# A change to a kernel

A Trainium2 kernel in Tile. Each change is traced through the code before it is run; then its result is given, and at the end why.

## The inputs

From the reference program:

~~~python
D_MODEL = 1024
BATCH = 1
SEQ = 512
DEPTH = 1
N_HEADS = 8
HEAD_DIM = 64
V_DIM = 2 * HEAD_DIM
QK_WIDTH = N_HEADS * 2 * HEAD_DIM
ATTN_WIDTH = N_HEADS * V_DIM
LRU_WIDTH = D_MODEL
LRU_BLOCKS = 8
LRU_BLOCK = LRU_WIDTH // LRU_BLOCKS
CONV_WIDTH = 4
LRU_C = 8.0
D_FF = 4 * D_MODEL
N_BUCKETS = 32
MAX_DISTANCE = 128
Q_BLOCK = 128
EPS = 1e-6
IN_WIDTH = 3 * QK_WIDTH // 2 * 0 + QK_WIDTH + QK_WIDTH + ATTN_WIDTH + 2 * LRU_WIDTH + 2 * D_MODEL
kernel_name = 'hybrid_diffattn_rglru_gated_block'
_drawn_inputs = setup_inputs
def setup_inputs(seed: int = 0) -> dict:
    key = jax.random.key(seed)
    ks = jax.random.split(key, 24)
    f32 = jnp.float32
    nrm = lambda k, shape, scale: jax.random.normal(k, shape, f32) * scale
    gain = lambda k, shape: 1.0 + 0.05 * jax.random.normal(k, shape, f32)
    x = jax.random.normal(ks[0], (BATCH, SEQ, D_MODEL), f32)
    u = jax.random.uniform(ks[15], (DEPTH, LRU_WIDTH), f32, minval=0.9, maxval=0.999)
    a0 = u ** (1.0 / LRU_C)
    lru_lambda = jnp.log(a0) - jnp.log1p(-a0)
    return {
        'x': x,
        'norm_mix_g': gain(ks[1], (DEPTH, D_MODEL)),
        'w_in': nrm(ks[2], (DEPTH, D_MODEL, IN_WIDTH), D_MODEL ** -0.5),
        'q_norm_g': gain(ks[3], (DEPTH, HEAD_DIM)),
        'k_norm_g': gain(ks[4], (DEPTH, HEAD_DIM)),
        'lambda_q1': nrm(ks[5], (DEPTH, HEAD_DIM), 0.1),
        'lambda_k1': nrm(ks[6], (DEPTH, HEAD_DIM), 0.1),
        'lambda_q2': nrm(ks[7], (DEPTH, HEAD_DIM), 0.1),
        'lambda_k2': nrm(ks[8], (DEPTH, HEAD_DIM), 0.1),
        'subln_g': gain(ks[9], (DEPTH, V_DIM)),
        'conv_w': nrm(ks[10], (DEPTH, CONV_WIDTH, LRU_WIDTH), CONV_WIDTH ** -0.5),
        'conv_b': nrm(ks[11], (DEPTH, LRU_WIDTH), 0.02),
        'w_rg_a': nrm(ks[12], (DEPTH, LRU_BLOCKS, LRU_BLOCK, LRU_BLOCK), LRU_BLOCK ** -0.5),
        'b_rg_a': nrm(ks[13], (DEPTH, LRU_BLOCKS, LRU_BLOCK), 0.02),
        'w_rg_x': nrm(ks[14], (DEPTH, LRU_BLOCKS, LRU_BLOCK, LRU_BLOCK), LRU_BLOCK ** -0.5),
        'b_rg_x': nrm(ks[16], (DEPTH, LRU_BLOCKS, LRU_BLOCK), 0.02),
        'lru_lambda': lru_lambda,
        'w_proj_attn': nrm(ks[17], (DEPTH, ATTN_WIDTH, D_MODEL), ATTN_WIDTH ** -0.5),
        'w_proj_rnn': nrm(ks[18], (DEPTH, LRU_WIDTH, D_MODEL), LRU_WIDTH ** -0.5),
        'w_out': nrm(ks[19], (DEPTH, D_MODEL, D_MODEL), D_MODEL ** -0.5),
        'norm_mlp_g': gain(ks[20], (DEPTH, D_MODEL)),
        'w_up': nrm(ks[21], (DEPTH, D_MODEL, D_FF), D_MODEL ** -0.5),
        'w_down': nrm(ks[22], (DEPTH, D_FF, D_MODEL), D_FF ** -0.5),
        'rel_bias': nrm(ks[23], (N_BUCKETS, N_HEADS), 0.5),
    }
def setup_inputs(seed=0):
    import zlib
    import numpy as np
    out = dict(_drawn_inputs(seed))
    spreads = {}
    factors = {'k_norm_g': 2.701, 'lambda_q1': 64.0, 'lambda_k2': 3.396, 'b_rg_a': 64.0, 'b_rg_x': 39.255}
    for name, (base, spread) in spreads.items():
        noise = np.random.default_rng([zlib.crc32(name.encode()), seed]).standard_normal(out[name].shape)
        drawn = base * np.exp(spread * noise) if base else spread * noise
        out[name] = __import__('jax').numpy.asarray(drawn.astype(out[name].dtype))
    for name, factor in factors.items():
        out[name] = (out[name] * factor).astype(out[name].dtype)
    return out
~~~

## The kernel

This version passes the check below. Lines that stand in the diff are not repeated here, as marked.

~~~python
import math
from contextlib import ExitStack
import numpy as np
import concourse.bass as bass
import concourse.tile as tile
from concourse import mybir
from concourse.masks import make_identity
from concourse._compat import with_exitstack
F32 = mybir.dt.float32
F32R = mybir.dt.float32r
I32 = mybir.dt.int32
AF = mybir.ActivationFunctionType
ALU = mybir.AluOpType
AX = mybir.AxisListType
P = 128
S = 512
DM = 1024
NT = S // P
KT = DM // P
NH = 8
DFF = 4096
EPS = 1e-6
LAMBDA_INIT = 0.8 - 0.6 * math.exp(0.0)
NBUCKET = 32
TW = 640
MASKED = -1e30
C_CW, C_CB, C_BA, C_BX, C_LM, C_QG, C_KG, C_SG = 0, 32, 40, 48, 56, 64, 65, 66
NSM = 67
@with_exitstack
def tile_block(ctx: ExitStack, tc: tile.TileContext, x, w_in, w_rga, w_rgx, w_pa, w_pr, w_o,
               w_up, w_dn, rel_bias, smalls, lamv, g_mix, g_mlp, onehot, out):
    nc = tc.nc
    cp = ctx.enter_context(tc.tile_pool(name="cp", bufs=1))
    dp = ctx.enter_context(tc.tile_pool(name="dp", bufs=1, space=bass.MemoryType.DRAM))
# ... lines 35 to 44 stand in the diff
            raw = wp.tile([P, a, b], F32, tag="wraw", name="wraw")
            nc.sync.dma_start(raw, src)
            hi = wp.tile([P, a, b], F32R, tag="whi", name="whi")
            A.copy(hi, raw)
            lo = wp.tile([P, a, b], F32R, tag="wlo", name="wlo")
            V.tensor_tensor(out=lo, in0=raw, in1=hi.bitcast(F32), op=ALU.subtract)
        return hi, lo
    def wcols(w, k0, c0):
        return wload(w[k0 * P:(k0 + 4) * P, c0:c0 + 256].rearrange("(k p) c -> p k c", p=P), 4, 256)
    def wrows(w, k0, c0):
        return wload(w[k0 * P:(k0 + 2) * P, c0:c0 + 512].rearrange("(k p) c -> p k c", p=P), 2, 512)
    def mm3(o, l, r, first, last):
        T.matmul(o, l[0], r[0], start=first, stop=False)
        T.matmul(o, l[0], r[1], start=False, stop=False)
        T.matmul(o, l[1], r[0], start=False, stop=last)
    def split(hi, lo, src, scale=None):
        if scale is None:
            A.copy(hi, src)
            V.tensor_tensor(out=lo, in0=src, in1=hi.bitcast(F32), op=ALU.subtract)
# ... lines 64 to 71 stand in the diff
                kk = 4 * u + k
                r = acts(kk)
# ... lines 74 to 80 stand in the diff
    G.memset(ones, 1.0)
    mhalf = cp.tile([P, 16], F32, name="mhalf")
    G.memset(mhalf, -0.5)
    def rstd_of(dst, ss, n, width):
        t = sm.tile([P, width], F32, tag="ms", name="ms")
# ... lines 86 to 98 stand in the diff
            d = [z[:, 4 * g:4 * g + 4, t * P:(t + 1) * P] for z in dst]
            split(d[0], d[1], pv)
    smt = cp.tile([P, NSM], F32, name="smt")
    with tc.tile_pool(name="p1", bufs=1) as p1:
        gb = p1.tile([P, DM], F32, name="gb")
        xs = []
        for t in range(NT):
            xt = p1.tile([P, DM], F32, tag="x", name="x", bufs=4)
            nc.sync.dma_start(xt, x[t * P:(t + 1) * P, :])
            xs.append(xt)
            if t == 0:
                G.dma_start(gb, g_mix.broadcast_to([P, DM]))
                G.dma_start(smt, smalls)
        for t in range(NT):
# ... lines 113 to 119 stand in the diff
        ts = slice(t * P, (t + 1) * P)
        return hT[0][:, k, ts], hT[1][:, k, ts]
    qg = cp.tile([P, 1], F32, name="qg")
    V.tensor_scalar(out=qg, in0=smt[:, C_QG:C_QG + 1], scalar1=0.125, scalar2=None, op0=ALU.mult)
    kg = smt[:, C_KG:C_KG + 1]
    sg = cp.tile([P, 1], F32, name="sg")
    V.tensor_scalar(out=sg, in0=smt[:, C_SG:C_SG + 1], scalar1=1.0 - LAMBDA_INIT, scalar2=None, op0=ALU.mult)
    hb = cp.tile([P, 16], F32, name="hb")
    V.tensor_scalar(out=hb, in0=smt[:, C_BA:C_BA + 16], scalar1=0.5, scalar2=None, op0=ALU.mult)
    lneg = cp.tile([P, 1], F32, name="lneg")
    sp = cp.tile([P, 3, KT], F32, name="sp")
    with tc.tile_pool(name="p2", bufs=1) as p2:
        lt = p2.tile([P, 2, 2, 64], F32, name="lt")
        G.dma_start(lt, lamv.rearrange("(o a b c) -> o a b c", o=1, a=2, b=2).broadcast_to([P, 2, 2, 64]))
        pr = p2.tile([P, 2, 64], F32, name="pr")
        V.tensor_tensor(out=pr, in0=lt[:, :, 0, :], in1=lt[:, :, 1, :], op=ALU.mult)
        ls = p2.tile([P, 2], F32, name="ls")
        V.tensor_reduce(out=ls, in_=pr, axis=AX.X, op=ALU.add)
        le = p2.tile([P, 2], F32, name="le")
        A.activation(le, ls, AF.Exp)
        V.scalar_tensor_tensor(out=lneg, in0=le[:, 1:2], scalar=-LAMBDA_INIT, in1=le[:, 0:1], op0=ALU.add, op1=ALU.subtract)
        lam = smt[:, C_LM:C_LM + KT]
        def t8(n):
            return p2.tile([P, KT], F32, name=n, tag=n)
        ab, e, den, s, s2, po, tmp, mx = (t8(n) for n in ("ab", "e", "den", "s", "s2", "po", "tmp", "mx"))
        A.activation(ab, lam, AF.Abs)
        A.activation(e, ab, AF.Exp, scale=-1.0)
        V.tensor_scalar(out=den, in0=e, scalar1=2.0, scalar2=None, op0=ALU.add)
        V.reciprocal(tmp, den)
        V.tensor_tensor(out=s, in0=e, in1=tmp, op=ALU.mult)
        V.tensor_tensor(out=s2, in0=s, in1=s, op=ALU.mult)
        V.memset(po, 1.0 / 17.0)
        for j in range(7, -1, -1):
            V.tensor_tensor(out=tmp, in0=po, in1=s2, op=ALU.mult)
            V.tensor_scalar(out=po, in0=tmp, scalar1=1.0 / (2 * j + 1), scalar2=None, op0=ALU.add)
        V.tensor_tensor(out=tmp, in0=po, in1=s, op=ALU.mult)
        V.tensor_scalar(out=mx, in0=lam, scalar1=-1.0, scalar2=0.0, op0=ALU.mult, op1=ALU.max)
        V.scalar_tensor_tensor(out=den, in0=tmp, scalar=2.0, in1=mx, op0=ALU.mult, op1=ALU.add)
        V.tensor_scalar(out=sp[:, 0, :], in0=den, scalar1=-4.0, scalar2=None, op0=ALU.mult)
        V.tensor_scalar(out=sp[:, 1, :], in0=den, scalar1=2.0, scalar2=None, op0=ALU.mult)
        oh = p2.tile([64, TW], F32, name="oh")
        G.dma_start(oh, onehot)
        rb = p2.tile([64, 32], F32, name="rb")
        G.memset(rb, 0.0)
        G.memset(rb[32:33, :], MASKED)
        G.dma_start(rb[0:NBUCKET, 0:NH], rel_bias)
        tb = p2.tile([32, TW], F32, name="tb")
        for c0, n in ((0, 512), (512, 128)):
            ps = psum("at")
            T.matmul(ps[:32, :n], rb, oh[:, c0:c0 + n], start=True, stop=True)
            V.tensor_copy(tb[:, c0:c0 + n], ps[:32, :n])
        tdram = dp.tile([NH, TW], F32, name="tdram")
        nc.sync.dma_start(tdram, tb[:NH, :])
        trep = dp.tile([NH, P * TW], F32, name="trep")
        nc.sync.dma_start(trep.rearrange("h (r y) -> h r y", r=P), tdram.rearrange("h (o y) -> h o y", o=1).broadcast_to([NH, P, TW]))
    rdram = dp.tile([NH, S], F32, name="rdram")
    es_act = ExitStack()
# ... lines 177 to 291 stand in the diff
            for a, (x0, y0) in enumerate(((0, 0), (0, 1), (1, 0))):
# ... lines 293 to 390 stand in the diff
    h2T = [fin.tile([P, KT, S], F32R, tag=f"h2T{j}", name=f"h2T{j}") for j in range(2)]
    x2, ss2 = [], []
    for t in range(NT):
        xt = fin.tile([P, DM], F32, tag="x2", name="x2", bufs=4)
# ... lines 395 to 404 stand in the diff
            mm3(ps[t], (mT[k][0][:, ts], mT[k][1][:, ts]), (u[0][:, k % 2, :], u[1][:, k % 2, :]), k == 0, k == KT - 1)
        if half == 0:
# ... lines 407 to 439 stand in the diff
                q = fin.tile([P, S], F32, tag="rsq", name="rsq", bufs=2)
                A.activation(q, r, AF.Square)
                f = 2 * j + c
                if f < 8:
                    u = fin.tile([P, 2, S], F32R, tag="up", name="up", bufs=11)
# ... lines 445 to 468 stand in the diff
    nf = np.maximum(n, 1).astype(np.float32)
    large = 16 + (np.log(nf / np.float32(16)) / np.float32(math.log(8.0)) * np.float32(16)).astype(np.int32)
    b = np.where(n < 16, n, np.minimum(large, NBUCKET - 1))
    oh = np.zeros((64, TW), np.float32)
    for y in range(TW):
        oh[b[y] if d[y] >= 0 else NBUCKET, y] = 1.0
    return oh
def kernel(**inputs):
    import concourse.bacc as _bacc
    from concourse.bass_utils import run_bass_kernel_spmd as _run
    g = {k: np.asarray(v) for k, v in inputs.items()}
    pt = lambda a: a.reshape(-1, KT, P).transpose(2, 0, 1).reshape(P, -1)
    smalls = np.concatenate([
        pt(g["conv_w"][0]), pt(g["conv_b"]), pt(g["b_rg_a"].reshape(1, DM)), pt(g["b_rg_x"].reshape(1, DM)), pt(g["lru_lambda"]),
        np.tile(g["q_norm_g"][0], 2).reshape(P, 1), np.tile(g["k_norm_g"][0], 2).reshape(P, 1), g["subln_g"][0].reshape(P, 1)], axis=1)
    lamv = np.concatenate([g["lambda_q1"][0], g["lambda_k1"][0], g["lambda_q2"][0], g["lambda_k2"][0]])
    ins = dict(x=g["x"][0], w_in=g["w_in"][0], w_rga=g["w_rg_a"][0], w_rgx=g["w_rg_x"][0], w_pa=g["w_proj_attn"][0],
               w_pr=g["w_proj_rnn"][0], w_o=g["w_out"][0], w_up=g["w_up"][0], w_dn=g["w_down"][0], rel_bias=g["rel_bias"],
               smalls=smalls, lamv=lamv, g_mix=g["norm_mix_g"], g_mlp=g["norm_mlp_g"], onehot=_onehot())
    nc = _bacc.Bacc("TRN2", target_bir_lowering=False, num_devices=1)
    arrays, args = {}, []
    for name, a in ins.items():
        a = np.ascontiguousarray(a)
        arrays[f"in_{name}_dram"] = a
        args.append(nc.dram_tensor(f"in_{name}_dram", a.shape, mybir.dt.from_np(a.dtype), kind="ExternalInput").ap())
    args.append(nc.dram_tensor("out_0_dram", (S, DM), F32, kind="ExternalOutput").ap())
    with tile.TileContext(nc) as tc:
        tile_block(tc, *args)
    r = _run(nc, [arrays], core_ids=[0])
    return r.results[0]["out_0_dram"].reshape(1, S, DM)
~~~

## The check

Each version is built for the chip and then run in the instruction-level simulator with its race detector on. The run must end, and the outputs must be finite and agree with the reference within bounds. A version can fail by a data race, a semaphore race, a deadlock, NaN or inf, wrong values, a read of memory that it has not written, or a refusal by the build. The simulator fills memory that was never written with NaN and refuses most reads of bytes that still belong to an earlier tile. Tile gives a tile its slot at its first write; tiles of one tag take their slots in the order in which the code first writes them, while other ready work may be reordered; a deadlock over slots is found when the kernel is built.

## Change 1, to the kernel above

~~~diff
--- before.py
+++ after.py
@@ -35,10 +35,15 @@
     wp = ctx.enter_context(tc.tile_pool(name="wp", bufs=3))
     hp = ctx.enter_context(tc.tile_pool(name="hp", bufs=1))
     sm = ctx.enter_context(tc.tile_pool(name="sm", bufs=4))
-    pp = ctx.enter_context(tc.tile_pool(name="pp", bufs=4, space=bass.MemoryType.PSUM))
+    es_ps = ExitStack()
+    def psum_pool(name):
+        es_ps.close()
+        return es_ps.enter_context(tc.tile_pool(name=name, bufs=1, space=bass.MemoryType.PSUM, reuse_waits="tile"))
+    pp = psum_pool("ppa")
+    nb = {"acc": 3, "at": 5}
     V, A, G, T = nc.vector, nc.scalar, nc.gpsimd, nc.tensor
     def psum(tag):
-        return pp.tile([P, 512], F32, tag=tag, name=tag)
+        return pp.tile([P, 512], F32, tag=tag, name=tag, bufs=nb[tag])
     WOFF = 400
     def wload(src, a, b):
         with tc.high_priority(offset=WOFF):
@@ -64,8 +69,8 @@
         else:
             A.activation(hi, src, AF.Copy, scale=scale)
             V.scalar_tensor_tensor(out=lo, in0=src, scalar=scale, in1=hi.bitcast(F32), op0=ALU.mult, op1=ALU.subtract)
-    def cols_proj(w, c0, acts, tag="acc"):
-        ps = [psum(tag), psum(tag)]
+    def cols_proj(w, c0, acts, done):
+        ps = [psum("acc"), psum("acc")]
         for u in range(2):
             hi, lo = wcols(w, 4 * u, c0)
             for k in range(4):
@@ -74,7 +79,22 @@
                 for c in range(2):
                     cs = slice(c * P, (c + 1) * P)
                     mm3(ps[c], (hi[:, k, cs], lo[:, k, cs]), r, kk == 0, kk == KT - 1)
-        return ps
+                if kk == KT - 1:
+                    done(ps)
+                yield 1.3
+    def run(g):
+        for _ in g:
+            pass
+    def weave(main, filler):
+        for want in main:
+            while want > 0:
+                got = next(filler, None)
+                if got is None:
+                    break
+                want -= got
+    def chain(*gs):
+        for g in gs:
+            yield from g
     ident = cp.tile([P, P], F32, name="ident")
     make_identity(nc, ident)
     ones = cp.tile([P, 1], F32, name="ones")
@@ -86,13 +106,15 @@
         V.tensor_scalar(out=t, in0=ss, scalar1=1.0 / n, scalar2=EPS, op0=ALU.mult, op1=ALU.add)
         G.tensor_tensor(out=dst, in0=t, in1=mhalf[:, :width], op=ALU.pow)
     hT = [hp.tile([P, KT, S], F32R, tag=f"hT{j}", name=f"hT{j}") for j in range(2)]
-    def norm_T(xt, ss, gb, t, dst, pool):
+    def norm_a(xt, ss, gb, pool):
         rs = sm.tile([P, 1], F32, tag="rs1", name="rs1")
         rstd_of(rs, ss, DM, 1)
         xn = pool.tile([P, DM], F32, tag="xn", name="xn", bufs=2)
         V.scalar_tensor_tensor(out=xn, in0=xt, scalar=rs, in1=gb, op0=ALU.mult, op1=ALU.mult)
+        return xn
+    def norm_b(xn, t, dst, tag):
         for g in range(2):
-            ps = psum("at")
+            ps = psum(tag)
             for b in range(4):
                 T.transpose(out=ps[:, b * P:(b + 1) * P], in_=xn[:, (4 * g + b) * P:(4 * g + b + 1) * P], identity=ident)
             pv = ps.rearrange("p (b q) -> p b q", b=4)
@@ -113,7 +135,7 @@
             ss = sm.tile([P, 1], F32, tag="ss1", name="ss1")
             sq = p1.tile([P, DM], F32, tag="sq", name="sq")
             A.activation(sq, xs[t], AF.Square, accum_out=ss)
-            norm_T(xs[t], ss, gb, t, hT, p1)
+            norm_b(norm_a(xs[t], ss, gb, p1), t, hT, "at")
     def h_act(k):
         return hT[0][:, k, :], hT[1][:, k, :]
     def h_tok(k, t):
@@ -177,115 +199,77 @@
     actp = es_act.enter_context(tc.tile_pool(name="actp", bufs=16, side="right", reuse_waits="tile"))
     es_at = ExitStack()
     wk = es_at.enter_context(tc.tile_pool(name="wk", bufs=1, reuse_waits="tile"))
-    qp = wk
     toep = []
     for h in range(NH):
         th_ = wk.tile([P, S], F32, tag=f"toep{h}", name=f"toep{h}")
         t0 = trep[h:h + 1, :]
         G.dma_start(th_, bass.AP(tensor=t0.tensor, offset=t0.offset + 127, ap=[[TW - 1, P], [1, S]]))
         toep.append(th_)
+    PT = []
+    for half in range(2):
+        PT.append([wk.tile([P, 2 + 2 * half, 256], F32R, name=f"pt{half}{z}", tag=f"pt{half}{z}") for z in range(2)])
+        for z in range(2):
+            G.memset(PT[half][z][:, 1 + 2 * half, 0:P].bitcast(F32), 0.0)
     def unit(name, dt=F32R):
         return actp.tile([P, 2, S], dt, tag="unit", name=name)
-    R, aT = [None] * KT, [None] * NH
+    R, aT, mT = [None] * KT, [None] * NH, [None] * KT
+    tgr, tga = [None] * KT, [None] * KT
     OQ, OK_, OV, OX, OG, OGA, OGR = (j * DM for j in range(7))
-    def rnn_chunk(j, rp):
-        def w2(name, dt=F32, bufs=1):
-            return rp.tile([P, S], dt, tag=name, name=name, bufs=bufs)
-        graw = rp.tile([P, 2, 2, P], F32, tag="graw", name="graw")
-        for z, wsrc in enumerate((w_rga, w_rgx)):
-            nc.sync.dma_start(graw[:, z], wsrc[2 * j:2 * j + 2].rearrange("n e f -> e n f"))
-        gw = [rp.tile([P, 2, 2, P], F32R, tag=f"gw{z}", name=f"gw{z}") for z in range(2)]
-        split(gw[0], gw[1], graw)
-        px = cols_proj(w_in, OX + 256 * j, h_act)
-        pg = cols_proj(w_in, OG + 256 * j, h_act)
-        for c in range(2):
-            t = 2 * j + c
-            p = px[c]
-            xc = w2("xc", bufs=2)
-            cw = lambda tap: smt[:, C_CW + 8 * tap + t:C_CW + 8 * tap + t + 1]
-            A.activation(xc, p, AF.Identity, scale=cw(3), bias=smt[:, C_CB + t:C_CB + t + 1])
-            for tap in range(3):
-                sh = 3 - tap
-                V.scalar_tensor_tensor(out=xc[:, sh:], in0=p[:, :S - sh], scalar=cw(tap), in1=xc[:, sh:], op0=ALU.mult, op1=ALU.add)
-            xh, xl = w2("xh", F32R), w2("xl", F32R)
-            split(xh, xl, xc)
-            th = []
-            for z in range(2):
-                ps = psum("at")
-                mm3(ps, (gw[0][:, z, c, :], gw[1][:, z, c, :]), (xh, xl), True, True)
-                tt = w2(f"tt{z}", bufs=2)
-                A.activation(tt, ps, AF.Tanh, scale=0.5, bias=hb[:, 8 * z + t:8 * z + t + 1])
-                th.append(tt)
-            w, ti = th
-            ae = w2("ae")
-            A.activation(ae, w, AF.Exp, scale=sp[:, 0, t:t + 1], bias=sp[:, 0, t:t + 1])
-            A.activation(w, w, AF.Tanh, scale=sp[:, 1, t:t + 1], bias=sp[:, 1, t:t + 1])
-            V.scalar_tensor_tensor(out=w, in0=ae, scalar=1.0, in1=w, op0=ALU.add, op1=ALU.mult)
-            V.scalar_tensor_tensor(out=ae, in0=w, scalar=2.0, in1=w, op0=ALU.subtract, op1=ALU.mult)
-            A.activation(ae, ae, AF.Sqrt, scale=-0.25)
-            V.tensor_scalar(out=w, in0=w, scalar1=-1.0, scalar2=1.0, op0=ALU.mult, op1=ALU.add)
-            V.scalar_tensor_tensor(out=xc, in0=ti, scalar=1.0, in1=xc, op0=ALU.add, op1=ALU.mult)
-            V.tensor_tensor(out=xc, in0=xc, in1=ae, op=ALU.mult)
-            V.tensor_tensor_scan(out=ae, data0=w, data1=xc, initial=0.0, op0=ALU.mult, op1=ALU.add)
-            g = pg[c]
-            c1 = math.sqrt(2.0 / math.pi)
-            q = w2("q", bufs=2)
-            A.activation(q, g, AF.Square)
-            V.tensor_scalar(out=q, in0=q, scalar1=0.044715 * c1, scalar2=c1, op0=ALU.mult, op1=ALU.add)
-            V.tensor_tensor(out=q, in0=g, in1=q, op=ALU.mult)
-            A.activation(q, q, AF.Tanh)
-            V.scalar_tensor_tensor(out=q, in0=q, scalar=1.0, in1=g, op0=ALU.add, op1=ALU.mult)
-            V.scalar_tensor_tensor(out=q, in0=q, scalar=0.5, in1=ae, op0=ALU.mult, op1=ALU.mult)
-            R[t] = rp.tile([P, 2, S], F32R, tag="R", name="R", bufs=8)
-            split(R[t][:, 0, :], R[t][:, 1, :], q)
-    def qkv_pair(j):
-        def proj(o):
+    def qkv_pair(j, qk, v):
+        def proj(o, bank):
             ws = [wcols(w_in, 4 * u, o + 256 * j) for u in range(2)]
-            bank = [psum("acc") for _ in range(2)]
             for t in range(NT):
+                if t % 2 == 0:
+                    bank.append(psum("acc"))
                 b = bank[t // 2][:, 256 * (t % 2):256 * (t % 2) + 256]
                 for k in range(KT):
                     w = ws[k // 4]
                     mm3(b, h_tok(k, t), (w[0][:, k % 4, :], w[1][:, k % 4, :]), k == 0, k == KT - 1)
-            return bank
-        qk = {}
-        for qi, o, gsc in ((0, OQ, qg), (1, OK_, kg)):
-            bank = proj(o)
-            qn = []
-            for b in bank:
-                n = wk.tile([P, S], F32, tag="qn", name="qn", bufs=4)
-                nv = n.rearrange("p (g d) -> p g d", g=8)
-                A.activation(n, b, AF.Square)
-                ss = sm.tile([P, 8], F32, tag="ss8", name="ss8")
-                V.tensor_reduce(out=ss, in_=nv, axis=AX.X, op=ALU.add)
-                rs = sm.tile([P, 8], F32, tag="rs8", name="rs8")
-                rstd_of(rs, ss, 64, 8)
-                V.tensor_tensor(out=nv, in0=b.rearrange("p (g d) -> p g d", g=8),
-                                in1=rs.rearrange("p (g o) -> p g o", o=1).broadcast_to([P, 8, 64]), op=ALU.mult)
-                qn.append(n)
-            for hh in range(2):
-                ps = psum("at")
-                for t in range(NT):
-                    c0 = 256 * (t % 2) + P * hh
-                    T.transpose(out=ps[:, t * P:(t + 1) * P], in_=qn[t // 2][:, c0:c0 + P], identity=ident)
-                d = unit("qkT")
-                split(d[:, 0, :], d[:, 1, :], ps, gsc)
-                qk[hh, qi] = d
-        vb = proj(OV)
-        v = []
-        for t2 in range(2):
-            vt = wk.tile([P, 2, 2, 256], F32R, tag="v", name="v", bufs=3)
-            split(vt[:, 0], vt[:, 1], vb[t2].rearrange("p (t c) -> p t c", t=2))
-            v.append(vt)
-        return qk, v
-    def head(h, qk, v):
-        def w2(name, bufs=1):
-            return wk.tile([P, S], F32, tag=name, name=name, bufs=bufs)
-        hh = h % 2
-        T_h = toep[h]
-        qT, kT = qk[hh, 0], qk[hh, 1]
-        av = psum("at")
-        for i in range(NT):
+                yield 2.6
+        def normed(b, qn):
+            n = wk.tile([P, S], F32, tag="qn", name="qn", bufs=4)
+            nv = n.rearrange("p (g d) -> p g d", g=8)
+            A.activation(n, b, AF.Square)
+            ss = sm.tile([P, 8], F32, tag="ss8", name="ss8")
+            V.tensor_reduce(out=ss, in_=nv, axis=AX.X, op=ALU.add)
+            rs = sm.tile([P, 8], F32, tag="rs8", name="rs8")
+            rstd_of(rs, ss, 64, 8)
+            V.tensor_tensor(out=nv, in0=b.rearrange("p (g d) -> p g d", g=8),
+                            in1=rs.rearrange("p (g o) -> p g o", o=1).broadcast_to([P, 8, 64]), op=ALU.mult)
+            qn.append(n)
+        def turn(qi, qn, gsc, hh):
+            ps = psum("at")
+            for t in range(NT):
+                c0 = 256 * (t % 2) + P * hh
+                T.transpose(out=ps[:, t * P:(t + 1) * P], in_=qn[t // 2][:, c0:c0 + P], identity=ident)
+            d = unit("qkT")
+            split(d[:, 0, :], d[:, 1, :], ps, gsc)
+            qk[hh, qi] = d
+        banks = {o: [] for o in (OQ, OK_, OV)}
+        qn = {o: [] for o in (OQ, OK_)}
+        pend = []
+        for o, qi, gsc in ((OQ, 0, qg), (OK_, 1, kg), (OV, None, None)):
+            for t, cost in enumerate(proj(o, banks[o])):
+                if t % 2 == 1:
+                    b = banks[o][t // 2]
+                    if o != OV:
+                        normed(b, qn[o])
+                    else:
+                        vt = wk.tile([P, 2, 2, 256], F32R, tag="v", name="v", bufs=4)
+                        split(vt[:, 0], vt[:, 1], b.rearrange("p (t c) -> p t c", t=2))
+                        v.append(vt)
+                if pend and t >= 2:
+                    turn(*pend.pop(0))
+                    cost += 0.45
+                yield cost
+            if o != OV:
+                pend = [(qi, qn[o], gsc, 0), (qi, qn[o], gsc, 1)]
+    def attn_pair(j, qk, v, pad):
+        st = {}
+        todo = []
+        def logits(s):
+            hh, i = s // NT, s % NT
+            qT, kT = qk[hh, 0], qk[hh, 1]
             n = P * (i + 1)
             N = max(256, n)
             lg = [psum("at"), psum("at")]
@@ -293,98 +277,227 @@
                 for c in range(2):
                     r = slice(64 * c, 64 * c + 64)
                     T.matmul(lg[c][:, :N], qT[r, x0, i * P:(i + 1) * P], kT[r, y0, :N], start=a == 0, stop=a == 2)
+            st[s] = lg
+        def soft_a(s):
+            hh, i = s // NT, s % NT
+            n = P * (i + 1)
+            lg = st[s]
             mx = sm.tile([P, 2], F32, tag="mx", name="mx")
-            pe = [w2("pe", 4), w2("pe", 4)]
-            for c in range(2):
-                V.tensor_tensor_reduce(out=pe[c][:, :n], in0=lg[c][:, :n], in1=T_h[:, 384 - P * i:512], scale=1.0, scalar=-3e38,
-                                       op0=ALU.add, op1=ALU.max, accum_out=mx[:, c:c + 1])
+            pe = [wk.tile([P, S], F32, tag="pe", name="pe", bufs=6) for _ in range(2)]
+            for c in range(2):
+                V.tensor_tensor_reduce(out=pe[c][:, :n], in0=lg[c][:, :n], in1=toep[2 * j + hh][:, 384 - P * i:512], scale=1.0,
+                                       scalar=-3e38, op0=ALU.add, op1=ALU.max, accum_out=mx[:, c:c + 1])
             nm = sm.tile([P, 2], F32, tag="nm", name="nm")
             V.tensor_scalar(out=nm, in0=mx, scalar1=-1.0, scalar2=None, op0=ALU.mult)
             sums = sm.tile([P, 2], F32, tag="sums", name="sums")
             for c in range(2):
                 A.activation(pe[c][:, :n], pe[c][:, :n], AF.Exp, bias=nm[:, c:c + 1], accum_out=sums[:, c:c + 1])
+            st[s] = pe, sums
+        def soft_b(s):
+            n = P * (s % NT + 1)
+            pe, sums = st[s]
             rc = sm.tile([P, 2], F32, tag="rc", name="rc")
             V.reciprocal(rc, sums)
             r2 = sm.tile([P, 1], F32, tag="r2", name="r2")
             V.tensor_scalar(out=r2, in0=rc[:, 1:2], scalar1=lneg, scalar2=None, op0=ALU.mult)
             V.tensor_scalar(out=pe[0][:, :n], in0=pe[0][:, :n], scalar1=rc[:, 0:1], scalar2=None, op0=ALU.mult)
             V.scalar_tensor_tensor(out=pe[0][:, :n], in0=pe[1][:, :n], scalar=r2, in1=pe[0][:, :n], op0=ALU.mult, op1=ALU.add)
+            st[s] = pe[0]
+        def turn(s):
+            i = s % NT
             tp = psum("at")
             for b in range(i + 1):
-                T.transpose(out=tp[:, b * P:(b + 1) * P], in_=pe[0][:, b * P:(b + 1) * P], identity=ident)
-            tv = tp[:, :n].rearrange("p (b q) -> p b q", b=i + 1)
+                T.transpose(out=tp[:, b * P:(b + 1) * P], in_=st[s][:, b * P:(b + 1) * P], identity=ident)
+            tv = tp[:, :P * (i + 1)].rearrange("p (b q) -> p b q", b=i + 1)
             half, qs = i // 2, slice((i % 2) * P, (i % 2) * P + P)
             pt = PT[half]
             split(pt[0][:, :i + 1, qs], pt[1][:, :i + 1, qs], tv)
+        def av(s):
+            hh, i = s // NT, s % NT
+            half = i // 2
+            pt = PT[half]
+            if half == 0:
+                st["av", hh] = psum("at")
+            o = st["av", hh]
+            for k in range(i + 1):
+                vt = v[k // 2]
+                mm3(o[:, 256 * half:256 * half + 256], (vt[:, 0, k % 2, P * hh:P * hh + P], vt[:, 1, k % 2, P * hh:P * hh + P]),
+                    (pt[0][:, k, :], pt[1][:, k, :]), k == 0, k == i)
+        def post_a(hh):
+            o = st["av", hh]
+            of = wk.tile([P, S], F32, tag="of", name="of", bufs=2)
+            sq = wk.tile([P, S], F32, tag="osq", name="osq")
+            A.copy(of, o)
+            A.activation(sq, o, AF.Square)
+            st["of", hh] = of, sq
+        def post_b(hh):
+            of, sq = st["of", hh]
+            ps = psum("at")
+            for t in range(NT):
+                T.matmul(ps[:, t:t + 1], sq[:, t * P:(t + 1) * P], ones, start=True, stop=True)
+            rs = sm.tile([P, NT], F32, tag="rs4", name="rs4")
+            rstd_of(rs, ps[:, :NT], P, NT)
+            G.dma_start(rdram[2 * j + hh, :].rearrange("(t p) -> p t", p=P), rs)
+        def post_c(hh):
+            rb_ = wk.tile([P, S], F32, tag="rb", name="rb")
+            G.dma_start(rb_, rdram[2 * j + hh:2 * j + hh + 1, :].broadcast_to([P, S]))
+            st["rb", hh] = rb_
+        def post_d(hh):
+            of = st["of", hh][0]
+            V.tensor_tensor(out=of, in0=of, in1=st["rb", hh], op=ALU.mult)
+            h = 2 * j + hh
+            aT[h] = unit("aT")
+            split(aT[h][:, 0, :], aT[h][:, 1, :], of, sg)
+        acts = {}
+        def at(step, f, *a):
+            acts.setdefault(step, []).append((f, a))
+        for s in range(2 * NT):
+            hh, i = s // NT, s % NT
+            at(s, logits, s)
+            at(s, soft_a, s)
+            at(s + 1, soft_b, s)
+            at(s + 2, turn, s)
             if i % 2 == 1:
-                for k in range(i + 1):
-                    vt = v[k // 2]
-                    mm3(av[:, 256 * half:256 * half + 256], (vt[:, 0, k % 2, P * hh:P * hh + P], vt[:, 1, k % 2, P * hh:P * hh + P]),
-                        (pt[0][:, k, :], pt[1][:, k, :]), k == 0, k == i)
-        of, sq = w2("of"), w2("osq")
-        A.copy(of, av)
-        A.activation(sq, av, AF.Square)
-        ps = psum("at")
-        for t in range(NT):
-            T.matmul(ps[:, t:t + 1], sq[:, t * P:(t + 1) * P], ones, start=True, stop=True)
-        rs = sm.tile([P, NT], F32, tag="rs4", name="rs4")
-        rstd_of(rs, ps[:, :NT], P, NT)
-        G.dma_start(rdram[h, :].rearrange("(t p) -> p t", p=P), rs)
-        rb_ = w2("rb")
-        G.dma_start(rb_, rdram[h:h + 1, :].broadcast_to([P, S]))
-        V.tensor_tensor(out=of, in0=of, in1=rb_, op=ALU.mult)
-        aT[h] = unit("aT")
-        split(aT[h][:, 0, :], aT[h][:, 1, :], of, sg)
-    trp = [None] * KT
-    tga = [None] * KT
-    def gate(dst, j, off):
-        ps = cols_proj(w_in, off + 256 * j, h_act)
-        u = unit("gate", F32)
-        for c in range(2):
-            A.activation(u[:, c, :], ps[c], AF.Tanh, scale=0.5)
-            dst[2 * j + c] = u[:, c, :]
-    mT = [None] * KT
-    def y_attn(j):
-        ps = cols_proj(w_pa, 256 * j, lambda k: (aT[k][:, 0, :], aT[k][:, 1, :]))
-        for c in range(2):
-            d = tga[2 * j + c]
-            V.scalar_tensor_tensor(out=d, in0=d, scalar=1.0, in1=ps[c], op0=ALU.add, op1=ALU.mult)
-    def y_rnn(j, mh):
-        ps = cols_proj(w_pr, 256 * j, lambda k: (R[k][:, 0, :], R[k][:, 1, :]))
-        for c in range(2):
-            t = 2 * j + c
-            m = trp[t]
-            V.scalar_tensor_tensor(out=m, in0=m, scalar=1.0, in1=ps[c], op0=ALU.add, op1=ALU.mult)
-            V.tensor_tensor(out=m, in0=m, in1=tga[t], op=ALU.add)
-            mT[t] = mh[0][:, t, :], mh[1][:, t, :]
-            split(mT[t][0], mT[t][1], m, 0.5)
-    PT = []
-    for half in range(2):
-        PT.append([wk.tile([P, 2 + 2 * half, 256], F32R, name=f"pt{half}{z}", tag=f"pt{half}{z}") for z in range(2)])
-        for z in range(2):
-            G.memset(PT[half][z][:, 1 + 2 * half, 0:P].bitcast(F32), 0.0)
-    qkv = qkv_pair(0)
+                at(s + 3, av, s)
+            if i == 3:
+                at(s + 3, post_a, hh)
+                at(s + 4, post_b, hh)
+                at(s + 5, post_c, hh)
+                at(s + 6, post_d, hh)
+        order = [post_d, post_c, post_b, av, post_a, turn, logits, soft_a, soft_b]
+        for step in sorted(acts):
+            for f, a in sorted(acts[step], key=lambda z: order.index(z[0])):
+                f(*a)
+            yield pad
+    def rnn_chunk(j, rp):
+        def w2(name, dt=F32, bufs=2):
+            return rp.tile([P, S], dt, tag=name, name=name, bufs=bufs)
+        graw = rp.tile([P, 2, 2, P], F32, tag="graw", name="graw")
+        for z, wsrc in enumerate((w_rga, w_rgx)):
+            nc.sync.dma_start(graw[:, z], wsrc[2 * j:2 * j + 2].rearrange("n e f -> e n f"))
+        gw = [rp.tile([P, 2, 2, P], F32R, tag=f"gw{z}", name=f"gw{z}") for z in range(2)]
+        c1 = math.sqrt(2.0 / math.pi)
+        d = [dict() for _ in range(2)]
+        def conv(px):
+            split(gw[0], gw[1], graw)
+            for c in range(2):
+                t, p = 2 * j + c, px[c]
+                cw = lambda tap: smt[:, C_CW + 8 * tap + t:C_CW + 8 * tap + t + 1]
+                xc = d[c]["xc"] = w2("xc")
+                A.activation(xc, p, AF.Identity, scale=cw(3), bias=smt[:, C_CB + t:C_CB + t + 1])
+                for tap in range(3):
+                    sh = 3 - tap
+                    V.scalar_tensor_tensor(out=xc[:, sh:], in0=p[:, :S - sh], scalar=cw(tap), in1=xc[:, sh:], op0=ALU.mult, op1=ALU.add)
+                d[c]["x2"] = w2("xh", F32R), w2("xl", F32R)
+                split(*d[c]["x2"], xc)
+        def gelu_a(pg):
+            for c in range(2):
+                q = d[c]["q"] = w2("q")
+                d[c]["g"] = pg[c]
+                A.activation(q, pg[c], AF.Square)
+            for c in range(2):
+                q = d[c]["q"]
+                V.tensor_scalar(out=q, in0=q, scalar1=0.044715 * c1, scalar2=c1, op0=ALU.mult, op1=ALU.add)
+                V.tensor_tensor(out=q, in0=d[c]["g"], in1=q, op=ALU.mult)
+        def gates():
+            for c in range(2):
+                t = 2 * j + c
+                th = []
+                for z in range(2):
+                    ps = psum("at")
+                    mm3(ps, (gw[0][:, z, c, :], gw[1][:, z, c, :]), d[c]["x2"], True, True)
+                    tt = w2(f"tt{z}")
+                    A.activation(tt, ps, AF.Tanh, scale=0.5, bias=hb[:, 8 * z + t:8 * z + t + 1])
+                    th.append(tt)
+                d[c]["th"] = th
+                ae = d[c]["ae"] = w2("ae")
+                A.activation(ae, th[0], AF.Exp, scale=sp[:, 0, t:t + 1], bias=sp[:, 0, t:t + 1])
+                A.activation(th[0], th[0], AF.Tanh, scale=sp[:, 1, t:t + 1], bias=sp[:, 1, t:t + 1])
+        def gelu_b():
+            for c in range(2):
+                q = d[c]["q"]
+                A.activation(q, q, AF.Tanh)
+                V.scalar_tensor_tensor(out=q, in0=q, scalar=1.0, in1=d[c]["g"], op0=ALU.add, op1=ALU.mult)
+        def lru():
+            for c in range(2):
+                (w, ti), ae, xc = d[c]["th"], d[c]["ae"], d[c]["xc"]
+                V.scalar_tensor_tensor(out=w, in0=ae, scalar=1.0, in1=w, op0=ALU.add, op1=ALU.mult)
+                V.scalar_tensor_tensor(out=ae, in0=w, scalar=2.0, in1=w, op0=ALU.subtract, op1=ALU.mult)
+                V.tensor_scalar(out=w, in0=w, scalar1=-1.0, scalar2=1.0, op0=ALU.mult, op1=ALU.add)
+                V.scalar_tensor_tensor(out=xc, in0=ti, scalar=1.0, in1=xc, op0=ALU.add, op1=ALU.mult)
+            for c in range(2):
+                A.activation(d[c]["ae"], d[c]["ae"], AF.Sqrt, scale=-0.25)
+        def scan():
+            for c in range(2):
+                (w, ti), ae, xc, q = d[c]["th"], d[c]["ae"], d[c]["xc"], d[c]["q"]
+                V.tensor_tensor(out=xc, in0=xc, in1=ae, op=ALU.mult)
+                V.tensor_tensor_scan(out=ae, data0=w, data1=xc, initial=0.0, op0=ALU.mult, op1=ALU.add)
+                V.scalar_tensor_tensor(out=q, in0=q, scalar=0.5, in1=ae, op0=ALU.mult, op1=ALU.mult)
+                t = 2 * j + c
+                R[t] = rp.tile([P, 2, S], F32R, tag="R", name="R", bufs=8)
+                split(R[t][:, 0, :], R[t][:, 1, :], q)
+        yield from cols_proj(w_in, OX + 256 * j, h_act, conv)
+        yield from cols_proj(w_in, OG + 256 * j, h_act, gelu_a)
+        gates()
+        gelu_b()
+        yield 2.6
+        lru()
+        yield 0
+        scan()
+        yield 0
+    def gate(dst, off):
+        for j in range(4):
+            def done(ps, j=j):
+                u = unit("gate", F32)
+                for c in range(2):
+                    A.activation(u[:, c, :], ps[c], AF.Tanh, scale=0.5)
+                    dst[2 * j + c] = u[:, c, :]
+            yield from cols_proj(w_in, off + 256 * j, h_act, done)
+    def y_attn():
+        for j in range(4):
+            def done(ps, j=j):
+                for c in range(2):
+                    d = tga[2 * j + c]
+                    V.scalar_tensor_tensor(out=d, in0=d, scalar=1.0, in1=ps[c], op0=ALU.add, op1=ALU.mult)
+            yield from cols_proj(w_pa, 256 * j, lambda k: (aT[k][:, 0, :], aT[k][:, 1, :]), done)
+    def y_rnn(mh):
+        for j in range(4):
+            def done(ps, j=j):
+                for c in range(2):
+                    t = 2 * j + c
+                    m = tgr[t]
+                    V.scalar_tensor_tensor(out=m, in0=m, scalar=1.0, in1=ps[c], op0=ALU.add, op1=ALU.mult)
+                    V.tensor_tensor(out=m, in0=m, in1=tga[t], op=ALU.add)
+                    mT[t] = mh[0][:, t, :], mh[1][:, t, :]
+                    split(mT[t][0], mT[t][1], m, 0.5)
+            yield from cols_proj(w_pr, 256 * j, lambda k: (R[k][:, 0, :], R[k][:, 1, :]), done)
+    qk, v = {}, []
+    run(qkv_pair(0, qk, v))
+    ga = gate(tga, OGA)
     for j in range(4):
-        head(2 * j, *qkv)
-        head(2 * j + 1, *qkv)
+        nqk, nv = {}, []
         if j < 3:
-            qkv = qkv_pair(j + 1)
+            fill = qkv_pair(j + 1, nqk, nv)
+            weave(attn_pair(j, qk, v, 2.6), fill)
+            run(fill)
+        else:
+            weave(attn_pair(j, qk, v, 2.6), ga)
+        qk, v = nqk, nv
     es_at.close()
-    es_rp = ExitStack()
-    rp = es_rp.enter_context(tc.tile_pool(name="rp", bufs=1, reuse_waits="tile"))
-    for j in range(4):
-        rnn_chunk(j, rp)
-    for j in range(4):
-        gate(tga, j, OGA)
-    for j in range(4):
-        y_attn(j)
-    for j in range(4):
-        gate(trp, j, OGR)
-    mh = [hp.tile([P, KT, S], F32R, tag=f"hT{j}", name=f"mT{j}") for j in range(2)]
-    for j in range(4):
-        y_rnn(j, mh)
-    es_rp.close()
+    pp = psum_pool("ppb")
+    nb = {"acc": 5, "at": 3}
+    with tc.tile_pool(name="rp", bufs=1, reuse_waits="tile") as rp:
+        fill = chain(ga, y_attn())
+        for j in range(4):
+            for cost in rnn_chunk(j, rp):
+                weave(iter([1.0 if cost else 5.2]), fill)
+        run(fill)
+        run(gate(tgr, OGR))
+        mh = [hp.tile([P, KT, S], F32R, tag=f"hT{j}", name=f"mT{j}") for j in range(2)]
+        run(y_rnn(mh))
     es_act.close()
+    pp = psum_pool("ppc")
+    nb = {"acc": 8}
     fin = ctx.enter_context(tc.tile_pool(name="fin", bufs=1, reuse_waits="tile"))
     gb2 = fin.tile([P, DM], F32, name="gb2")
     nc.sync.dma_start(gb2, g_mlp.broadcast_to([P, DM]))
@@ -395,10 +508,25 @@
         nc.sync.dma_start(xt, x[t * P:(t + 1) * P, :])
         x2.append(xt)
         ss2.append(sm.tile([P, 2], F32, tag="ss2", name="ss2"))
+    def add_x2(ps, t, half):
+        cs = slice(512 * half, 512 * half + 512)
+        V.tensor_tensor(out=x2[t][:, cs], in0=ps, in1=x2[t][:, cs], op=ALU.add)
+        sq = fin.tile([P, S], F32, tag="relu", name="sq2", bufs=2)
+        A.activation(sq, x2[t][:, cs], AF.Square, accum_out=ss2[t][:, half:half + 1])
+    def norm2_a(t):
+        s1 = sm.tile([P, 1], F32, tag="ss1", name="ssx")
+        V.tensor_tensor(out=s1, in0=ss2[t][:, 0:1], in1=ss2[t][:, 1:2], op=ALU.add)
+        return norm_a(x2[t], s1, gb2, fin)
+    def up_mm(ps, us, ts):
+        for c in range(2):
+            cs = slice(c * P, (c + 1) * P)
+            for k in range(KT):
+                u = us[k // 4]
+                mm3(ps[c][:, ts], (u[0][:, k % 4, cs], u[1][:, k % 4, cs]), (h2T[0][:, k, ts], h2T[1][:, k, ts]), k == 0, k == KT - 1)
+    xn2 = [None] * NT
     for half in range(2):
-        cs = slice(512 * half, 512 * half + 512)
+        us = [wrows(w_o, 2 * u, 512 * half) for u in range(4)]
         ps = [psum("acc") for _ in range(NT)]
-        us = [wrows(w_o, 2 * u, 512 * half) for u in range(4)]
         def mm(t, k):
             u = us[k // 2]
             ts = slice(t * P, (t + 1) * P)
@@ -407,33 +535,27 @@
             for k in range(KT):
                 for t in range(NT):
                     mm(t, k)
-        for t in range(NT):
-            if half == 1:
+            for t in range(NT):
+                add_x2(ps[t], t, 0)
+        else:
+            for t in range(NT):
                 for k in range(KT):
                     mm(t, k)
-            V.tensor_tensor(out=x2[t][:, cs], in0=ps[t], in1=x2[t][:, cs], op=ALU.add)
-            sq = fin.tile([P, S], F32, tag="m", name="sq2", bufs=2)
-            A.activation(sq, x2[t][:, cs], AF.Square, accum_out=ss2[t][:, half:half + 1])
-            if half == 1:
-                s1 = sm.tile([P, 1], F32, tag="ss1", name="ssx")
-                V.tensor_tensor(out=s1, in0=ss2[t][:, 0:1], in1=ss2[t][:, 1:2], op=ALU.add)
-                norm_T(x2[t], s1, gb2, t, h2T, fin)
+                add_x2(ps[t], t, 1)
+                xn2[t] = norm2_a(t)
+                if t > 0:
+                    norm_b(xn2[t - 1], t - 1, h2T, "acc")
+    early = []
+    for j in range(2):
+        us = [wcols(w_up, 4 * u, 256 * j) for u in range(2)]
+        ps = [psum("acc"), psum("acc")]
+        up_mm(ps, us, slice(0, 256))
+        early.append((ps, us))
+        if j == 0:
+            norm_b(xn2[3], 3, h2T, "acc")
     for ch in range(2):
         up = []
-        for j in range(8):
-            f0 = 2048 * ch + 256 * j
-            if ch == 0 and j < 2:
-                ps = [psum("acc"), psum("acc")]
-                us = [wcols(w_up, 4 * u, f0) for u in range(2)]
-                for hf in range(2):
-                    ts = slice(256 * hf, 256 * hf + 256)
-                    for c in range(2):
-                        cs = slice(c * P, (c + 1) * P)
-                        for k in range(KT):
-                            u = us[k // 4]
-                            mm3(ps[c][:, ts], (u[0][:, k % 4, cs], u[1][:, k % 4, cs]), (h2T[0][:, k, ts], h2T[1][:, k, ts]), k == 0, k == KT - 1)
-            else:
-                ps = cols_proj(w_up, f0, lambda k: (h2T[0][:, k, :], h2T[1][:, k, :]))
+        def relu2(ps, j):
             for c in range(2):
                 r = fin.tile([P, S], F32, tag="relu", name="relu", bufs=2)
                 A.activation(r, ps[c], AF.Relu)
@@ -445,24 +567,39 @@
                     u = u[:, 0, :], u[:, 1, :]
                 else:
                     if f == 8:
-                        uh = [hp.tile([P, KT, S], F32R, tag=f"hT{z}", name=f"upT{z}") for z in range(2)]
+                        uh[:] = [hp.tile([P, KT, S], F32R, tag=f"hT{z}", name=f"upT{z}") for z in range(2)]
                     u = uh[0][:, f - 8, :], uh[1][:, f - 8, :]
                 split(u[0], u[1], q)
                 up.append(u)
+        uh = []
+        for j in range(8):
+            if ch == 0 and j < 2:
+                ps, us = early[j]
+                up_mm(ps, us, slice(256, 512))
+                relu2(ps, j)
+            else:
+                run(cols_proj(w_up, 2048 * ch + 256 * j, lambda k: (h2T[0][:, k, :], h2T[1][:, k, :]), lambda ps: relu2(ps, j)))
         for half in range(2):
             cs = slice(512 * half, 512 * half + 512)
-            ps = [psum("at") for _ in range(NT)]
+            us = []
+            ps = [psum("acc") for _ in range(NT)]
+            def mm(f, t):
+                hi, lo = us[f // 2]
+                ts = slice(t * P, (t + 1) * P)
+                mm3(ps[t], (up[f][0][:, ts], up[f][1][:, ts]), (hi[:, f % 2, :], lo[:, f % 2, :]), f == 0, f == 15)
             for u in range(8):
-                hi, lo = wrows(w_dn, 16 * ch + 2 * u, 512 * half)
-                for k in range(2):
-                    f = 2 * u + k
-                    for t in range(NT):
-                        ts = slice(t * P, (t + 1) * P)
-                        mm3(ps[t], (up[f][0][:, ts], up[f][1][:, ts]), (hi[:, k, :], lo[:, k, :]), f == 0, f == 15)
+                us.append(wrows(w_dn, 16 * ch + 2 * u, 512 * half))
+                if u < 6:
+                    for f in (2 * u, 2 * u + 1):
+                        for t in range(NT):
+                            mm(f, t)
             for t in range(NT):
+                for f in range(12, 16):
+                    mm(f, t)
                 V.tensor_tensor(out=x2[t][:, cs], in0=ps[t], in1=x2[t][:, cs], op=ALU.add)
                 if ch == 1:
                     nc.sync.dma_start(out[t * P:(t + 1) * P, cs], x2[t][:, cs])
+    es_ps.close()
 def _onehot():
     d = 511 - np.arange(TW)
     n = np.maximum(d, 0)
~~~

### Trace

1. Hunks in order.
- PSUM: one pool with four slots per tag becomes `psum_pool`, closed and reopened through `es_ps`; `nb` gives acc 3 / at 5 ("ppa"), acc 5 / at 3 ("ppb"), acc 8 ("ppc").
- `cols_proj` becomes a generator with a `done` callback; `run`, `weave`, `chain` are added.
- `norm_T` splits into `norm_a` (tag xn, bufs 2) and `norm_b`.
- Attention: `PT` moves up; `qkv_pair` and `attn_pair` are stepped and woven; v bufs 3→4, pe 4→6, of 1→2; `rnn_chunk` is staged with bufs 2; `ga` is woven into pair 3 and then into the rnn phase.
- w_out phase: `add_x2`, `norm2_a`, delayed `norm_b`; the `early` loop loads w_up for j=0,1 and multiplies columns 0:256 only.
- MLP: columns 256:512 of `early` follow later; the down projection uses tag acc, with f=12..15 per token tile.

2. Pool release order. `wp`, `hp`, `sm` enter `ctx`; PSUM pools live on `es_ps`, are alone in PSUM, and each is closed before the next opens. Banks: 3+5, 5+3, 8, each [128,512] fp32 = 2 KiB, eight in total. `psum` reads `pp` and `nb` as closure variables, so rebinding takes effect.

3. Does `ga` carry a PSUM tile across the ppa→ppb switch? `acts` has steps 0..13 (s=7: post_d at 13), so 14 yields of 2.6. Each filler yield is 1.3: 2.6−1.3=1.3, then 1.3−1.3=0 (2.6 is twice 1.3 in binary too), so two per step, 28 yields. `cols_proj` yields 8 times per j. After 28 yields j=0,1,2 are done and j=3 stands after kk=3. Its two acc tiles were taken from "ppa" with `ps = [psum("acc"), psum("acc")]`. Then `pp = psum_pool("ppb")` runs `es_ps.close()`, and `chain(ga, y_attn())` resumes kk=4..7 and `done(ps)` on those same tiles of the closed pool. Their banks now belong to "ppb", which fills all eight. This is a use after release with half-accumulated sums in the banks.

4. What meets those banks first? In the rnn phase the first act is `rnn_chunk(0)`: `cols_proj(..., conv)` takes two ppb acc tiles, issues kk=0 with `start=True`, yields 1.3; `weave(iter([1.0]), fill)` then resumes `ga` at kk=4 on the ppa tiles. Either the builder rejects an access to a tile of a released pool, or the release follows all accessors, in which case ppb tiles wait for `done` of ga j=3. The Tile release rule is not among the printed lines. If ppb allocation waits per tile (`reuse_waits="tile"`), the first ppb tile lands on a bank whose earlier tile may be these, and PE order is not fixed across tags, so it could resolve; a cycle is possible too, since wp slots are ordered: ga j=3 at kk=3 has loaded u=0 only, and the rnn chunk's `wcols` is written before ga's u=1 load. whi order: ga-u0, rnn-u0, ga-u1, rnn-u1. With 3 slots, ga-u1 gets the third slot without waiting on rnn-u0. No cycle there. The outcome for this access is open: refusal, stale-tile read, or clean.

5. Weight slots in `early` (wp bufs=3, tags wraw, whi, wlo). j=0 writes whi A0, A1; j=1 writes B0, B1. A0 and A1 are read again by `up_mm(ps, us, slice(256, 512))`, so four whi tiles. B1 needs a slot: it frees when A0's last reader ends, the second-half matmuls of j=0. Those need h2T tokens 2,3 (`norm_b(xn2[3], ...)`) and ps of j=0, not B1. The first-half matmuls of j=1 for k≥4 need B1 and stand earlier in the code, but ready work may be reordered, and the second half of j=0 writes tiles already allocated. acc order: ps(j=0) two, norm_b two, ps(j=1) two; ps(j=1)[0] is first written with B0. No cycle; the scheduler can move j=0's second half ahead.

6. The w_out phase already held four `us` with 3 slots in half 1, where t loops outside k: `mm(t,k)` for t=0 needs us[3], and us[0] is freed only after t=3, k=0,1. The passing code has this, resolved by reordering: t=1..3 k=0,1 run first if ps[1..3] can be first written. New: acc order is ps0, norm_b(0) after ps1, then ps2, norm_b(1), ps3. First writes in code order: ps0, ps1, nb0a, nb0b, ps2, nb1a, nb1b, ps3. Tiles of one tag are first written in that order. ps2 must follow nb0a. nb0a transposes xn2[0], which needs `add_x2(ps[0], 0, 1)`, which needs mm(0, k=6,7), which needs us[3].

7. Follow it. us[3]'s whi needs one of three slots held by us[0..2]. us[0] is released after mm(2, 0..1) and mm(3, 0..1); us[1], us[2] likewise have readers at t=2,3. mm(2,0) is the first write of ps[2], which cannot precede nb0a. nb0a waits on us[3]; us[3] waits on mm(2,0). This is a cycle on every schedule. Before the change `norm_T` used `psum("at")`, another tag, so ps[2], ps[3] were free to start; `norm_b(xn2[t - 1], t - 1, h2T, "acc")` puts the transposes into the same ordered tag. Slot count does not help: eight acc slots are plentiful, the order binds. The build finds such a cycle.

8. PSUM flags in `early`. `up_mm` first half: `start` at k=0 on columns 0:256, group finished; second half `start` on 256:512 clears the bank's bits, not the data, as the Trainium skill's "PSUM — Partial Sum Buffer" states. Columns 0:256 are complete and only read by `relu2`. `av` halves follow the same pattern: half 0 is finished at step s=1+3 before half 1 starts. Sound.

9. `early` j=0 reads h2T columns 0:256 (tokens 0,1), written by norm_b(0), norm_b(1) in the loop; token 2 at t=3; token 3 after j=0. All written before the 256:512 reads. xn bufs 2: xn2[2] waits for norm_b(0), written earlier; fine.

10. Attention steps. PT[0] of head 1 is written by `turn(4)` at step 6; `av(1)` read it at step 4. PT[1]: `turn(6)` at step 8, `av(3)` at step 6. `av` precedes `turn` within a step. at-banks: av, two logits, tp, post_b, plus filler turns, five slots; logits free after `soft_a`. `av` of head 0 is freed by `post_a` at step 6, head 1's is taken at step 8. Fits. pe: two per step, live three steps, six slots.

11. Down projection: f=12..15 use us[6], us[7], two tiles within three slots; all ps are first written at f=0 in order. No cycle.

12. Weighing. Step 7 is a slot cycle certain from the printed lines and found at build. Step 3's access to tiles of a closed pool might be refused earlier during tracing, but that rests on builder behaviour not printed; its runtime form would come after the build. The forecast is a deadlock found by the build, with refusal as the second candidate.

Verdict before the run: it deadlocks (chance of passing: 7 in 100).

### Result

The version deadlocked.

~~~text
DeadlockException: Deadlock detected!
Tile whi_5267 (needed by I-5268, InstTensorCopy from kernel.py::53) is waiting for a slot of tag 'whi' (without tag= or offset=, a tile's tag is its name) of pool 'wp' (bufs=3); all of that tag's slots are held by whi_5249, whi_5255, whi_5261.
Tile wraw_5533 (needed by I-5534, InstDMACopy from kernel.py::51) is waiting for a slot of tag 'wraw' (without tag= or offset=, a tile's tag is its name) of pool 'wp' (bufs=3); all of that tag's slots are held by wraw_5265, wraw_5457, wraw_5463.
If the tiles on a line above must be live at the same time, raise bufs= for their tag or give some of them another tag.
  line 632, in kernel: with tile.TileContext(nc) as tc:
~~~

## Trying a fix

Step 7 found it: in half 1, `whi_5267` is `us[3]`, held out by `us[0]` to `us[2]` (5249, 5255, 5261); `wraw_5265` is its raw tile, and 5457, 5463 and waiting `wraw_5533` belong to `early`. Every `ps` needs its first write before `norm_b`, freeing `us[0]` without more SBUF.

~~~diff
--- before.py
+++ after.py
@@ -539,6 +539,9 @@
                 add_x2(ps[t], t, 0)
         else:
+            for k in range(2):
+                for t in range(NT):
+                    mm(t, k)
             for t in range(NT):
-                for k in range(KT):
+                for k in range(2, KT):
                     mm(t, k)
                 add_x2(ps[t], t, 1)
~~~

`us[0]` now serves all four tokens before any transpose takes an acc tile, so `us[3]` gets its slot. Each sum keeps its k order and bank, and no space is added. `early` still needs four weight tiles in three slots, but the second half of j=0 is free to run ahead. The main risk is step 3: `ga` writes tiles of a closed pool. Tracing accepted that, yet the simulator has not run it. Chance of passing: 77 in 100.

The patched version passed the check.

The pass confirms that first-writing all four `ps` before `norm_b` removes the cycle, that the `early` loads get by on three slots, and that `ga` may cross the PSUM pools in the simulator; the patched version was not run on a chip. The patch cures the fault and keeps the change except in one point. It gives up finishing token 0 before the other tokens start: k=0,1 of all four now stand ahead of it. The try's "keeps its k order and bank" is too strong about the bank: each sum still has one bank to itself, but the patch changes the first-write order of the acc tiles, so which bank `ps[2]` or `ps[3]` gets may change.

## Why change 1 failed

The deciding rule comes from the check's statement: tiles of one tag are first written in the order in which the code writes them. With the transposes on "acc", `ps[2]` and `ps[3]` queue behind tiles that need `us[3]`. The message names only the `whi` and `wraw` links; the `acc` links come from the code. The earlier kernel had the same four loads on three slots, but `norm_T` used `psum("at")`, so all four `ps` could start and free `us[0]`.

On a chip. The build stops while the instructions are being ordered, so no program exists and nothing reaches a chip.

The trace in hindsight. Steps 6 and 7 decided it, with the real cycle. Two statements are shown false. Step 3's flat "This is a use after release" is refuted by the patched version, which keeps those lines and passes. Step 10's "live three steps" holds for `pe[0]` alone: `soft_b` is the last reader of `pe[1]`, one step after `soft_a` writes it.

Steps 3 and 4 rested on unprinted builder behaviour. The count holds (14 steps, 28 yields, `ga` at j=3 after kk=3), and the builder does not refuse the access, nor does the simulator report a stale read; the release likely follows the last accessor. That settles nothing about the chip.

Step 5's "No cycle" for two `early` trips on three slots was hidden behind the first deadlock, and the patched version bears it out. Step 7's "Slot count does not help" concerns `acc`, where the order binds; its point that the order is the obstacle is what the patch acts on.

To carry over. When a change moves tiles onto a tag that a loop already uses, write out that tag's first-write order and check whether any tile placed earlier in it depends on a load that needs a slot freed only by tiles placed later. Look first where more loads of one tag than its `bufs` are written before the first of them is used, because such code already depends on reordering. A long list alone is no sign of it: the down projection loads eight `us` but uses most of them as they are loaded, and never needs more than three at once.
